# A change to a kernel

A Trainium2 kernel in raw Bass. Each change is traced through the code before it is run; then its result is given, and at the end why.

## The reference

~~~python
import jax, jax.numpy as jnp
from jax import lax
import numpy as np
D_MODEL = 4096
BATCH = 1
SEQ = 256
DEPTH = 1
D_MIX = D_MODEL
W_LRU = D_MIX // 2
W_ATT = D_MIX - W_LRU
LRU_BLOCKS = 16
LRU_BW = W_LRU // LRU_BLOCKS
CONV_W = 4
C_RG = 8.0
N_HEADS = 16
HEAD_DIM = W_ATT // N_HEADS
GRID_W = 64
WIN_R = 8
WIN_C = 16
EPS = 1e-6
D_IN = 2 * W_LRU + 4 * W_ATT
kernel_name = "hybrid_rglru_natten_parallel_heads"
def rms_norm(x, g):
    x32 = x.astype(jnp.float32)
    y = x32 * lax.rsqrt(jnp.mean(x32 * x32, axis=-1, keepdims=True) + EPS)
    return (y * g.astype(jnp.float32)).astype(x.dtype)
def _lin_combine(left, right):
    a_l, b_l = left
    a_r, b_r = right
    return a_l * a_r, a_r * b_l + b_r
def rglru_bidir(xa, conv_w, conv_b, wa, ba, wx, bx, lam):
    B, S, W = xa.shape
    xp = jnp.pad(xa, ((0, 0), (CONV_W // 2, CONV_W - 1 - CONV_W // 2), (0, 0)))
    xc = sum(xp[:, j:j + S] * conv_w[j] for j in range(CONV_W)) + conv_b
    xb = xc.reshape(B, S, LRU_BLOCKS, LRU_BW)
    r = jax.nn.sigmoid((jnp.einsum('bsnk,enkj->ebsnj', xb, wa).reshape(2, B, S, W)
                        + ba[:, None, None]).astype(jnp.float32))
    i = jax.nn.sigmoid((jnp.einsum('bsnk,enkj->ebsnj', xb, wx).reshape(2, B, S, W)
                        + bx[:, None, None]).astype(jnp.float32))
    log_a = -C_RG * r * jax.nn.softplus(-lam.astype(jnp.float32))[:, None, None]
    a = jnp.exp(log_a)
    b = jnp.sqrt(-jnp.expm1(2.0 * log_a)) * (i * xc.astype(jnp.float32)[None])
    _, h_f = lax.associative_scan(_lin_combine, (a[0], b[0]), axis=1)
    _, h_b = lax.associative_scan(_lin_combine, (a[1], b[1]), axis=1, reverse=True)
    return (h_f + h_b).astype(xa.dtype)
def neighbourhood_attention(q, k, v, rpb):
    B, S, H, Dh = q.shape
    rows = S // GRID_W
    kr = min(WIN_R, rows)
    kc = WIN_C
    scale = Dh ** -0.5
    qg = q.reshape(B, rows, GRID_W, H, Dh)
    kg = k.reshape(B, rows, GRID_W, H, Dh)
    vg = v.reshape(B, rows, GRID_W, H, Dh)
    col = jnp.arange(GRID_W)
    c_start = jnp.clip(col - kc // 2, 0, GRID_W - kc)
    col_idx = c_start[:, None] + jnp.arange(kc)
    col_off = col_idx - col[:, None] + (WIN_C - 1)
    def row_block(args):
        r, q_row = args
        r_start = jnp.clip(r - kr // 2, 0, rows - kr)
        row_idx = r_start + jnp.arange(kr)
        ridx = row_idx[:, None, None]
        cidx = col_idx[None]
        kb = kg[:, ridx, cidx]
        vb = vg[:, ridx, cidx]
        row_off = row_idx - r + (WIN_R - 1)
        bias = rpb[:, row_off[:, None, None], col_off[None]]
        bias = jnp.transpose(bias, (0, 2, 1, 3)).astype(jnp.float32)
        s = jnp.einsum('bchd,bkcwhd->bhckw', q_row, kb).astype(jnp.float32) * scale + bias
        p = jax.nn.softmax(s.reshape(B, H, GRID_W, kr * kc), axis=-1)
        p = p.reshape(B, H, GRID_W, kr, kc).astype(v.dtype)
        return jnp.einsum('bhckw,bkcwhd->bchd', p, vb)
    out = lax.map(row_block, (jnp.arange(rows), jnp.moveaxis(qg, 1, 0)))
    return jnp.moveaxis(out, 0, 1).reshape(B, S, H * Dh)
def hybrid_layer(x, cond, norm_g, w_ada, b_ada, w_in, conv_w, conv_b, lru_wa, lru_ba,
                 lru_wx, lru_bx, lru_lambda, rpb, gn_lru, gn_att, w_out):
    B, S, D = x.shape
    mod = cond @ w_ada + b_ada
    shift, scl, gate = jnp.split(mod, 3, axis=-1)
    h = rms_norm(x, norm_g) * (1.0 + scl[:, None]) + shift[:, None]
    p = h @ w_in
    cuts = [W_LRU, 2 * W_LRU, 2 * W_LRU + W_ATT, 2 * W_LRU + 2 * W_ATT, 2 * W_LRU + 3 * W_ATT]
    xa, ga, q, k, v, gb = jnp.split(p, cuts, axis=-1)
    ya = rglru_bidir(xa, conv_w, conv_b, lru_wa, lru_ba, lru_wx, lru_bx, lru_lambda)
    ya = rms_norm(ya, gn_lru) * jax.nn.silu(ga)
    yb = neighbourhood_attention(q.reshape(B, S, N_HEADS, HEAD_DIM),
                                 k.reshape(B, S, N_HEADS, HEAD_DIM),
                                 v.reshape(B, S, N_HEADS, HEAD_DIM), rpb)
    yb = rms_norm(yb, gn_att) * jax.nn.silu(gb)
    y = jnp.concatenate([ya, yb], axis=-1) @ w_out
    return x + gate[:, None] * y
def setup_inputs(seed: int = 0) -> dict:
    key = jax.random.key(seed)
    ks = jax.random.split(key, 20)
    nrm = jax.random.normal
    f32 = jnp.float32
    u = jax.random.uniform(ks[12], (DEPTH, 2, W_LRU), f32, 0.9, 0.999)
    a0 = u ** (1.0 / C_RG)
    return {
        "x": nrm(ks[0], (BATCH, SEQ, D_MODEL), f32),
        "c": nrm(ks[1], (BATCH, D_MODEL), f32),
        "norm_g": 1.0 + 0.01 * nrm(ks[2], (DEPTH, D_MODEL), f32),
        "w_ada": nrm(ks[3], (DEPTH, D_MODEL, 3 * D_MODEL), f32) * (0.5 * D_MODEL ** -0.5),
        "b_ada": 0.01 * nrm(ks[4], (DEPTH, 3 * D_MODEL), f32),
        "w_in": nrm(ks[5], (DEPTH, D_MODEL, D_IN), f32) * D_MODEL ** -0.5,
        "conv_w": nrm(ks[6], (DEPTH, CONV_W, W_LRU), f32) * CONV_W ** -0.5,
        "conv_b": 0.01 * nrm(ks[7], (DEPTH, W_LRU), f32),
        "lru_wa": nrm(ks[8], (DEPTH, 2, LRU_BLOCKS, LRU_BW, LRU_BW), f32) * LRU_BW ** -0.5,
        "lru_ba": 0.01 * nrm(ks[9], (DEPTH, 2, W_LRU), f32),
        "lru_wx": nrm(ks[10], (DEPTH, 2, LRU_BLOCKS, LRU_BW, LRU_BW), f32) * LRU_BW ** -0.5,
        "lru_bx": 0.01 * nrm(ks[11], (DEPTH, 2, W_LRU), f32),
        "lru_lambda": jnp.log(a0) - jnp.log1p(-a0),
        "rpb": 0.1 * nrm(ks[13], (DEPTH, N_HEADS, 2 * WIN_R - 1, 2 * WIN_C - 1), f32),
        "gn_lru": 1.0 + 0.01 * nrm(ks[14], (DEPTH, W_LRU), f32),
        "gn_att": 1.0 + 0.01 * nrm(ks[15], (DEPTH, W_ATT), f32),
        "w_out": nrm(ks[16], (DEPTH, D_MIX, D_MODEL), f32) * D_MIX ** -0.5,
        "final_g": 1.0 + 0.01 * nrm(ks[17], (D_MODEL,), f32),
    }
def reference(x, c, norm_g, w_ada, b_ada, w_in, conv_w, conv_b, lru_wa, lru_ba, lru_wx,
              lru_bx, lru_lambda, rpb, gn_lru, gn_att, w_out, final_g):
    cond = jax.nn.silu(c)
    for l in range(DEPTH):
        x = hybrid_layer(x, cond, norm_g[l], w_ada[l], b_ada[l], w_in[l], conv_w[l], conv_b[l],
                         lru_wa[l], lru_ba[l], lru_wx[l], lru_bx[l], lru_lambda[l], rpb[l],
                         gn_lru[l], gn_att[l], w_out[l])
    return rms_norm(x, final_g)
_drawn_inputs = setup_inputs
def setup_inputs(seed=0):
    import zlib
    import numpy as np
    out = dict(_drawn_inputs(seed))
    spreads = {}
    factors = {'norm_g': 8.0,
     'b_ada': 6.088,
     'conv_b': 8.0,
     'lru_wa': 3.927,
     'lru_ba': 64.0,
     'lru_bx': 64.0,
     'rpb': 7.263,
     'gn_lru': 62.898,
     'gn_att': 62.475,
     'final_g': 31.851}
    for name, (base, spread) in spreads.items():
        noise = np.random.default_rng([zlib.crc32(name.encode()), seed]).standard_normal(out[name].shape)
        drawn = base * np.exp(spread * noise) if base else spread * noise
        out[name] = __import__('jax').numpy.asarray(drawn.astype(out[name].dtype))
    for name, factor in factors.items():
        out[name] = (out[name] * factor).astype(out[name].dtype)
    return out
~~~

## The kernel

This version passes the check below. Parts that the changes do not touch are left out, as marked.

~~~python
from concourse import mybir
import concourse.bass as bass
ALU = mybir.AluOpType
ACT = mybir.ActivationFunctionType
AX = mybir.AxisListType.X
F32 = mybir.dt.float32
F32R = mybir.dt.float32r
P = 128
D = 4096
S = 256
TOK = S // P
W = 2048
# ... lines 13 to 18 left out
ROWS = S // GW
# ... lines 20 to 27 left out
KT = D // P // NSB
SBW = KT * P
CT = 512
NT = D_IN // CT
GK = 2
GPT = KT // GK
WCH = 2
# ... lines 35 to 37 left out
TPI = 3
NI = NT // TPI
API = 8
APS = NI * API
GSB = NT * GPT
NCO = D // CT
# ... lines 44 to 52 left out
def build(nc, x, c, norm_g, w_ada, b_ada, w_in, conv_w, conv_b, lru_wa, lru_ba, lru_wx, lru_bx,
# ... lines 54 to 56 left out
        at = top[0]
# ... lines 58 to 60 left out
    def place(name, shape, at, dt=F32):
        return nc.alloc_sbuf_tensor_at(name, [P] + shape, dt, offset=at)
    def sem(name):
        return nc.alloc_semaphore(name)
    TB = TOK * CT * 4
    at_p = region(NT * TB)
    at_h = region(2 * KT * S * 4)
    at_h32 = region(KT * S * 4 + 32)
    at_xs = region(TOK * SBW * 4)
    at_mod = region(2 * SBW * 4)
    at_wst = region(NW * WCH * GK * CT * 4)
    at_ast = region(NA * SBW * 4)
    at_whi = region(NG * GK * CT * 4)
    at_wlo = region(NG * GK * CT * 4)
    proj = place("proj", [NT, TOK, CT], at_p)
    h_hi = place("h_hi", [KT, S], at_h, F32R)
    h_lo = place("h_lo", [KT, S], at_h + KT * S * 4, F32R)
    xs = place("xs", [TOK, SBW], at_xs)
    h32 = place("h32", [KT, S], at_h32)
    mod = place("mod", [2, SBW], at_mod)
    w_st = place("w_st", [NW, WCH, GK, CT], at_wst)
    a_st = place("a_st", [NA, SBW], at_ast)
    w_hi = place("w_hi", [NG, GK, CT], at_whi, F32R)
    w_lo = place("w_lo", [NG, GK, CT], at_wlo, F32R)
    xfull = place("xfull", [TOK, D], at_p)
    maskfill = place("maskfill", [GW * NH * NRO * GW // P], at_p + GB * TB)
    qkT = place("qkT", [2, S], at_xs)
    prob = place("prob", [2, TOK, S], at_xs + 2048)
    probT = place("probT", [2, S], at_xs + 6144)
    bias = place("bias", [2, TOK, S], at_h32)
    sig = place("sig", [TOK, CT], at_h32 + 4096)
    yB_hi = place("yB_hi", [NH, S], at_p + KB * TB, F32R)
    yB_lo = place("yB_lo", [NH, S], at_p + VB * TB, F32R)
    yA_hi = place("yA_hi", [NB, S], at_p + GA * TB, F32R)
    yA_lo = place("yA_lo", [NB, S], at_p + XB * TB, F32R)
    yA = place("yA", [NB, S], at_p + XB * TB)
    XPAD = S + 4
    xaT = place("xaT", [2, XPAD], at_h)
    gaS = place("gaS", [2, S], at_h + 2080)
    xc = place("xc", [2, 2, S], at_h + 4128)
    hsq = place("hsq", [2, S], at_h + 8224)
    hacc = place("hacc", [2, S], at_h + 10272)
    rv = place("rv", [2, 2, S], at_h + 12320)
    ib = place("ib", [2, 2, S], at_h + 16416)
    wa_ = place("wa_", [2, 2, S], at_h + 20512)
    fing = place("fing", [D], at_h)
    xres = place("xres", [2, TOK, CT], at_h32)
    mod2 = place("mod2", [2, SBW], at_xs)
    at_gw = region(4096)
    gate_wt = [place("gate_wt0", [2, 2, 2, P], at_gw), place("gate_wt1", [2, 2, 2, P], at_p + (GB + 3) * TB)]
# ... lines 111 to 118 left out
    st = place("st", [64], region(256))
    fss = place("fss", [TOK, NCO], region(64))
    mx = place("mx", [2, TOK], region(32))
    es = place("es", [4, TOK], region(32))
    ST_SS, ST_RT, ST_R, ST_EPS, ST_B, ST_BR, ST_A, ST_AR, ST_F, ST_FR = 0, 2, 4, 6, 8, 10, 12, 14, 16, 18
    banks = [nc.alloc_psum_tensor(f"bank{i}", [P, 512], F32) for i in range(8)]
    acc = [banks[0:2], banks[2:4], banks[4:6]]
    side = [banks[6], banks[7], banks[4], banks[5]]
# ... lines 127 to 130 left out
    evac_done, ada_step = sem("evac_done"), sem("ada_step")
    mod_ps, mod_cols, xs_landed, xs_scaled = sem("mod_ps"), sem("mod_cols"), sem("xs_landed"), sem("xs_scaled")
    xT_ps, h32_ready, hh_ready, hl_ready = sem("xT_ps"), sem("h32_ready"), sem("hh_ready"), sem("hl_ready")
    par_landed, par_ps, par_ready, cond_ready = sem("par_landed"), sem("par_ps"), sem("par_ready"), sem("cond_ready")
    consts_ready, x_landed, rstd_ready = sem("consts_ready"), sem("x_landed"), sem("rstd_ready")
# ... lines 136 to 155 left out
        sem("sigc_ready"), sem("xroot_ready"), sem("lam_ready"), sem("elam_ready"), sem("fsum_ready"))
    dve_step, act_step, pool_step = sem("dve_step"), sem("act_step"), sem("pool_step")
    x_v = x.rearrange("b (t p) d -> p (b t) d", p=P)
    out_v = out.rearrange("b (t p) d -> p (b t) d", p=P)
    w_in_v = w_in.rearrange("l (k p) n -> p (l k) n", p=P)
# ... lines 161 to 168 stand in the diff
        if isinstance(t, int):
            v = proj[:, t, :, :]
        else:
            v = proj[:, bass.ds(t, 1), :, :].rearrange("p a t n -> p (a t) n")
        return v if tok is None else v[:, tok, :]
# ... lines 174 to 178 left out
    with block:
        @block.sync
        def _(sp):
            def w_in_chunk(s, i, tile_col, u, half):
# ... lines 183 to 185 left out
                src = w_in_v[:, k0:k0 + WCH * GK, bass.ds(tile_col * CT, CT)]
                if not (isinstance(n, int) and n < NW):
                    sp.wait_ge(lo_ready, n * 2 - 4)
                sp.dma_start(w_st[:, base % NW, :, :, :].rearrange("p a b n -> p (a b) n"), src).then_inc(w_landed[base % NW], 16)
            def ada_dma(n0, i, q, col0):
                n = i * API + (n0 + q)
                j = i * (API // 2) + q // 2
                src = w_ada_v[:, bass.ds(j, 1), col0:col0 + SBW].rearrange("p a n -> p (a n)")
                if not (isinstance(n, int) and n < NA):
                    sp.wait_ge(ada_step, n - (NA - 1))
                sp.dma_start(a_st[:, q % NA, :], src).then_inc(a_landed[q % NA], 16)
            def ada_col(s, q):
                return (D if q % 2 == 1 else 0) + s * SBW
            for q in range(API):
                ada_dma(0, 0, q, ada_col(0, q))
# ... lines 201 to 206 stand in the diff
            def step(s, i, last):
                for n in range(2 * TPI):
                    for q in ada_with(n, last):
                        ada_dma((s + 1) * APS, i, q, ada_col(s + 1, q))
                    if not (s == 0 and isinstance(i, int) and i == 0 and n < NW):
                        w_in_chunk(s, i, i * TPI + n // 2, n // 2, n % 2)
            for s in range(NSB - 1):
                step(s, 0, False)
                with sp.Fori(1, NI - 1) as i:
                    step(s, i, False)
                step(s, NI - 1, True)
            s = NSB - 1
            for t in range(NT):
                for half in range(2):
                    n = 2 * t + half
                    if n == 0:
                        sp.wait_ge(gbias_landed, 16)
                    for q in gate1_with(n):
                        ada_dma(NSB * APS, q // API, q % API, 2 * D + (q % 2) * SBW)
                    w_in_chunk(s, t // TPI, LAST[t], t % TPI, half)
            for n in range(GOUT // WCH):
                tile, half = n // (GPO // WCH), n % (GPO // WCH)
                wc = NSB * NT * 2 + n
                sp.wait_ge(lo_ready, wc * 2 - 4)
                k0 = (W // P if tile < NCO else 0) + half * WCH * GK
                sp.dma_start(w_st[:, wc % NW, :, :, :].rearrange("p a b n -> p (a b) n"),
                             w_out_v[:, k0:k0 + WCH * GK, (tile % NCO) * CT:(tile % NCO + 1) * CT]).then_inc(w_landed[wc % NW], 16)
                for g in range(NB // 2):
                    if n == gate_wt_with(g):
                        if g == 1:
                            sp.wait_ge(yB_lo_r, NH // 2)
                        if g >= 2:
                            sp.wait_ge(gate_ps, 2 * (g - 1))
                        for k, w in enumerate((lru_wa, lru_wx)):
                            for e in range(2):
                                sp.dma_start(gate_wt[g % 2][:, k, e, :, :],
                                             w[0, e, 2 * g:2 * g + 2, :, :].rearrange("n k j -> k n j")).then_inc(gwt_landed[g % 2], 16)
                for q in gate2_with(n):
                    cn = (NSB + 1) * APS + q
                    sp.wait_ge(ada_step, cn - (NA - 1))
                    j = q % (APS // 2)
                    col = 2 * D + (2 + q // (APS // 2)) * SBW
                    sp.dma_start(a_st[:, cn % NA, :], w_ada_v[:, j, col:col + SBW]).then_inc(a_landed[cn % NA], 16)
            for t in range(NCO):
                sp.wait_ge(fin_ready, t + 1)
                sp.dma_start(out_v[:, :, t * CT:(t + 1) * CT], out_tile(t)).then_inc(out_stored, 16)
            sp.wait_ge(out_stored, 16 * NCO)
        @block.gpsimd
        def _(pool):
            steps = [0]
            def link(ins):
                steps[0] += 1
                ins.then_inc(pool_step, 1)
                pool.wait_ge(pool_step, steps[0])
            pool.memset(st[:, ST_EPS:ST_EPS + 1], EPS).then_inc(eps_ready, 1)
            link(pool.memset(ident[:], 0.0))
# ... lines 263 to 281 stand in the diff
            last_c = GW - WIN_C
            n_store = 0
            for ro in range(NRO):
                tab = rpb[0, :, RO0 + ro, :]
                for c0, nc_, tstep, istep, t0, k0 in (
                    (0, HALF, -1, 0, WIN_C - 1, 0),
                    (HALF, last_c + 1, 0, 1, WIN_C - 1 - HALF, 0),
                    (last_c + HALF + 1, HALF - 1, -1, 0, WIN_C - 1 - HALF - 1, last_c),
                ):
                    src = bass.AP(tensor=tab.tensor, offset=tab.offset + t0,
# ... lines 292 to 295 left out
                    pool.dma_start(dst, src).then_inc(img_stored, 16)
                    n_store += 1
            for s in range(1, NSB):
                pool.wait_ge(xT_ps, 4 * s)
                pool.dma_start(xs[:], x_v[:, :, s * SBW:(s + 1) * SBW]).then_inc(xs_landed, 16)
                scale_xs(s)
# ... lines 302 to 304 left out
            pool.dma_start(mod[0:1, :, :].rearrange("p a n -> p (a n)"), b_gate[:, 0:2 * SBW]).then_inc(gbias_landed, 16)
# ... lines 306 to 320 left out
            pool.dma_start(mod2[0:1, :, :].rearrange("p a n -> p (a n)"), b_gate[:, 2 * SBW:4 * SBW]).then_inc(gbias_landed, 16)
            for g in range(NB // 2):
                for e in range(2):
                    pool.wait_ge(ri_ready, 2 * g + e + 1)
                    pool.tensor_tensor(ib[:, e, :, :], ib[:, e, :, :], xc[:, g % 2, :, :], ALU.mult).then_inc(ixc_ready, 1)
                pool.wait_ge(h_ready, g + 1)
                pool.tensor_tensor(hsq[:], rv[:, 0, :, :], rv[:, 0, :, :], ALU.mult).then_inc(hsq_ready, 1)
# ... lines 328 to 332 left out
            pool.dma_start(fing[:], final_g.rearrange("(a n) -> a n", a=1).to_broadcast([P, D])).then_inc(fing_landed, 16)
            for t in range(2):
                pool.dma_start(xres[:, t, :, :], x_v[:, :, t * CT:(t + 1) * CT]).then_inc(xres_landed[t], 16)
            for t in range(NCO):
# ... lines 337 to 340 left out
                for tok in range(TOK):
                    pool.tensor_tensor(o[:, tok, :], o[:, tok, :], gate, ALU.mult).then_inc(pool_step, 1)
# ... lines 343 to 346 left out
                if t + 2 < NCO:
                    pool.wait_ge(t3_ready, t + 1)
                    pool.dma_start(xres[:, t % 2, :, :], x_v[:, :, (t + 2) * CT:(t + 3) * CT]).then_inc(xres_landed[t % 2], 16)
# ... lines 350 to 352 left out
                for tok in range(TOK):
                    ins = pool.tensor_tensor(o[:, tok, :], o[:, tok, :], fing[:, t * CT:(t + 1) * CT], ALU.mult)
                ins.then_inc(t4_ready, 1)
        @block.scalar
        def _(act):
            steps = [0]
            def link(ins):
                steps[0] += 1
                ins.then_inc(act_step, 1)
                act.wait_ge(act_step, steps[0])
            def dma(dst, src):
                act.dma_start(dst, src).then_inc(par_landed, 16)
# ... lines 365 to 367 left out
            dma(r[64:128, 0, :], b_ada[:, 0:2 * D].rearrange("l (n p) -> (l n) p", p=P))
# ... lines 369 to 372 left out
            dma(r[0:32, 2, :], lru_bx.rearrange("l e (n p) -> (l e n) p", p=P))
            dma(r[32:64, 2, :], lru_lambda.rearrange("l e (n p) -> (l e n) p", p=P))
            dma(r[64:80, 2, :], gn_att.rearrange("l (n p) -> (l n) p", p=P))
            act.wait_ge(par_ps, 1)
            act.copy(par[:], side[0][:, 0:NPAR]).then_inc(par_ready, 1)
            act.wait_ge(par_ready, 1)
            act.activation(cond[:], par[:, C_C:C_C + 32], ACT.Sigmoid).then_inc(sigc_ready, 1)
            act.wait_ge(x_landed, 16)
            for tok in range(TOK):
                link(act.activation(xfull[:, tok, :], xfull[:, tok, :], ACT.Square,
                                    accum_out=st[:, ST_SS + tok:ST_SS + tok + 1]))
            act.wait_ge(eps_ready, 1)
            act.activation(st[:, ST_RT:ST_RT + 2], st[:, ST_SS:ST_SS + 2], ACT.Sqrt,
                           bias=st[:, ST_EPS:ST_EPS + 1], scale=1.0 / D).then_inc(xroot_ready, 1)
            act.wait_ge(lam_ready, 1)
            act.activation(tl[:, 1, :], tl[:, 0, :], ACT.Exp, scale=-1.0).then_inc(elam_ready, 1)
            def split_hi(gr, slot_chunk, n_chunk, which, slot_gr, wait_used):
                if which == 0:
                    act.wait_ge(w_landed[slot_chunk], n_chunk)
# ... lines 392 to 394 left out
            def split_h(s, g):
                if s > 0:
                    act.wait_ge(gran_used, s * GSB - GPT + g + 1)
                act.wait_ge(h32_ready, 4 * s + g + 1)
                act.copy(h_hi[:, 2 * g:2 * g + 2, :], h32[:, 2 * g:2 * g + 2, :]).then_inc(hh_ready, 1)
            def step(s, i, first):
                for u in range(TPI):
                    for g in range(GPT):
                        n = u * GPT + g
# ... lines 404 to 407 left out
                        gr = i * (TPI * GPT) + (s * GSB + n)
                        used = not (isinstance(gr, int) and gr < NG)
                        split_hi(gr, c0 % NW, (i * (2 * TPI // NW) + c0 // NW + 1) * 16, n % 2, n % NG, used)
            for s in range(NSB - 1):
                step(s, 0, True)
                with act.Fori(1, NI) as i:
                    step(s, i, False)
            def copy_qkT(h):
# ... lines 416 to 418 left out
                act.copy(qkT[:].rearrange("p a n -> p (a n)"), side[2][:]).then_inc(qkT_ready, 1)
            def exps(h):
                act.wait_ge(s_ready, 2 * h + 2)
                for tok in range(TOK):
                    act.activation(prob[:, h % 2, tok, :], prob[:, h % 2, tok, :], ACT.Exp,
                                   bias=mx[:, h % 2, tok:tok + 1], accum_out=es[:, h % 4, tok:tok + 1]).then_inc(p_ready, 1)
            def copy_probT(h):
                act.wait_ge(pT_ps, h + 1)
                act.wait_ge(o_ps, h) if h >= 1 else None
                act.copy(probT[:].rearrange("p a n -> p (a n)"), side[0][:]).then_inc(pT_ready, 1)
            def scale_o(h):
                act.wait_ge(o_ps, h + 1)
                act.wait_ge(rinv_ready, h + 1)
                for tok in range(TOK):
                    ins = act.activation(head(QB, h, tok), side[1][:, tok * P:(tok + 1) * P], ACT.Copy,
# ... lines 434 to 439 left out
            def norm_B():
                act.wait_ge(o_ready, NH)
                for tok in range(TOK):
                    link(act.activation(proj[:, VB:VB + 4, tok, :], proj[:, QB:QB + 4, tok, :], ACT.Square,
                                        accum_out=st[:, ST_B + tok:ST_B + tok + 1]))
                act.activation(st[:, ST_BR:ST_BR + 2], st[:, ST_B:ST_B + 2], ACT.Sqrt,
                               bias=st[:, ST_EPS:ST_EPS + 1], scale=1.0 / W).then_inc(rB_ready, 1)
            def yB_upper(r):
                act.wait_ge(yBT_ps, r + 1)
                for k in range(2):
                    n = 2 * r + k
                    ins = act.activation(yB_hi[:, n, :], side[2 + r % 2][:, k * S:(k + 1) * S], ACT.Copy,
# ... lines 452 to 476 left out
            def lru_transposed(g):
# ... lines 478 to 482 left out
                act.copy(xaT[:, :, 2:2 + S], side[0][:].rearrange("p (k n) -> p k n", k=2)).then_inc(xaT_ready, 1)
            def lru_gate_sigmoid(g):
# ... lines 485 to 487 left out
                act.activation(gaS[:], side[2][:].rearrange("p (k n) -> p k n", k=2), ACT.Sigmoid).then_inc(gsig_ready, 1)
            def lru_sigmoids(g, e):
                act.wait_ge(gate_ps, 2 * g + e + 1)
                if g >= 1:
                    act.wait_ge(y_ready, g)
                    act.wait_ge(hsq_ready, g)
                for k in range(2):
                    n = e * NB + 2 * g + k
                    act.activation(rv[:, e, k, :], side[1][:, k * S:(k + 1) * S], ACT.Sigmoid,
                                   bias=par[:, C_BA + n:C_BA + n + 1]).then_inc(r_ready, 1)
                    ins = act.activation(ib[:, e, k, :], side[3][:, k * S:(k + 1) * S], ACT.Sigmoid,
                                         bias=par[:, C_BX + n:C_BX + n + 1])
                ins.then_inc(ri_ready, 1)
# ... lines 501 to 517 left out
            def norm_A():
                act.wait_ge(ssA_ps, 1)
                act.activation(st[:, ST_AR:ST_AR + 2], side[0][:, 0:2], ACT.Sqrt,
                               bias=st[:, ST_EPS:ST_EPS + 1], scale=1.0 / W).then_inc(rA_ready, 1)
            def gate_copy(n):
                act.wait_ge(gate_bc_ps, n + 1)
                m = mod if n < 4 else mod2
                act.copy(m[:, (n % 4) // 2, (n % 2) * CT:(n % 2 + 1) * CT], side[1 + n % 3][:]).then_inc(gate_ready, 1)
            def squares(t):
                act.wait_ge(t3_ready, t + 1)
                for tok in range(TOK):
                    if t + tok > 0:
                        act.wait_ge(fss_ready, 2 * t + tok)
                    act.activation(side[0][:], out_tile(t)[:, tok, :], ACT.Square,
                                   accum_out=fss[:, tok, t:t + 1]).then_inc(fss_ready, 1)
            for g in range(GOUT):
                for n in range(NB // 2):
                    k = g - LRU_STEP * n
                    if k == 4:
# ... lines 537 to 545 stand in the diff
                    if k == LRU_Y + 3:
                        yA_upper(n)
                if g == NORM_A_AT + 3:
                    norm_A()
                for n in range(NCO):
                    if g == gate_bc_at(n) + 3:
# ... lines 552 to 558 left out
            act.activation(st[:, ST_FR:ST_FR + 2], st[:, ST_F:ST_F + 2], ACT.Sqrt,
                           bias=st[:, ST_EPS:ST_EPS + 1], scale=1.0 / D).then_inc(rF_ready, 1)
        @block.vector
        def _(dve):
            steps = [0]
            def link(ins):
                steps[0] += 1
                ins.then_inc(dve_step, 1)
                dve.wait_ge(dve_step, steps[0])
            dve.wait_ge(sigc_ready, 1)
            dve.tensor_tensor(cond[:], cond[:], par[:, C_C:C_C + 32], ALU.mult).then_inc(cond_ready, 1)
            dve.wait_ge(cond_ready, 1)
            lam = par[:, C_LAM:C_LAM + 32]
            dve.scalar_tensor_tensor(out=tl[:, 0, :], in0=lam, scalar=-1.0, in1=lam, op0=ALU.mult, op1=ALU.max).then_inc(lam_ready, 1)
            def ada(n, slot, n_land, acc_t, which, cnd, first, back):
                dve.wait_ge(a_landed[slot], n_land)
                if first:
                    dve.tensor_scalar(acc_t[:, which, :], a_st[:, slot, :], cnd, None, ALU.mult).then_inc(ada_step, 1)
                    return
                dve.wait_ge(ada_step, n - (back - 1))
                dve.scalar_tensor_tensor(out=acc_t[:, which, :], in0=a_st[:, slot, :], scalar=cnd,
                                         in1=acc_t[:, which, :], op0=ALU.mult, op1=ALU.add).then_inc(ada_step, 1)
            def ada_in(s, i, q):
                n = i * API + (s * APS + q)
                j = i * (API // 2) + q // 2
                first = isinstance(i, int) and i == 0 and q < 2
                if first and s > 0:
                    dve.wait_ge(mod_ps, s)
                cnd = cond[:, j:j + 1] if isinstance(j, int) else cond[:, bass.ds(j, 1)]
                ada(n, q % NA, (i * (API // NA) + ((s * APS + q) // NA + 1)) * 16, mod, 1 - q % 2, cnd, first, 2)
# ... lines 589 to 592 left out
            def split_h(s, g):
                dve.wait_ge(hh_ready, 4 * s + g + 1)
                dve.tensor_tensor(h_lo[:, 2 * g:2 * g + 2, :], h32[:, 2 * g:2 * g + 2, :],
                                  h_hi[:, 2 * g:2 * g + 2, :].bitcast(F32), ALU.subtract).then_inc(hl_ready, 1)
            def evac(s, t, tile, buf):
                n = t + s * NT
                dve.wait_ge(gran_used, n * GPT + GPT)
                if s > 0:
                    dve.wait_ge(evac_done, n - (NT - 1) if s < NSB - 1 else NT * (NSB - 1))
                for tok in range(TOK):
                    if s == 0:
                        ins = dve.tensor_copy(proj_at(tile, tok), acc[buf][tok][:])
                    else:
                        ins = dve.tensor_tensor(proj_at(tile, tok), proj_at(tile, tok), acc[buf][tok][:], ALU.add)
                ins.then_inc(evac_done, 1)
            def mod_columns(s):
                dve.wait_ge(mod_ps, s + 1)
                b0 = s * KT
                link(dve.tensor_tensor(mcols[:, 2, :], side[0][:, 0:KT], par[:, C_BSC + b0:C_BSC + b0 + KT], ALU.add))
                dve.tensor_tensor(mcols[:, 1, :], side[0][:, KT:2 * KT], par[:, C_BSH + b0:C_BSH + b0 + KT], ALU.add).then_inc(mod_cols, 1)
                dve.scalar_tensor_tensor(out=mcols[:, 0, :], in0=mcols[:, 2, :], scalar=1.0,
                                         in1=par[:, C_NG + b0:C_NG + b0 + KT], op0=ALU.add, op1=ALU.mult).then_inc(mod_cols, 1)
                dve.wait_ge(mod_cols, 2 * s + 2)
            def modulate(s, r):
                dve.wait_ge(xT_ps, 4 * s + r + 1)
                if r == 0 and s > 0:
# ... lines 619 to 632 stand in the diff
            dve.wait_ge(elam_ready, 1)
            link(dve.tensor_scalar(sr, y, 2.0, None, ALU.add))
            link(dve.reciprocal(sr, sr))
            link(dve.tensor_tensor(sr, sr, y, ALU.mult))
            link(dve.tensor_tensor(s2, sr, sr, ALU.mult))
            link(dve.tensor_scalar(pl, s2, 1.0 / 19, None, ALU.mult))
            for k in (17, 15, 13, 11, 9, 7, 5, 3):
                link(dve.scalar_tensor_tensor(out=pl, in0=pl, scalar=1.0 / k, in1=s2, op0=ALU.add, op1=ALU.mult))
            link(dve.scalar_tensor_tensor(out=pl, in0=pl, scalar=1.0, in1=sr, op0=ALU.add, op1=ALU.mult))
            link(dve.tensor_scalar(s2, lam, -1.0, 0.0, ALU.mult, ALU.max))
            link(dve.scalar_tensor_tensor(out=pl, in0=pl, scalar=2.0, in1=s2, op0=ALU.mult, op1=ALU.add))
            dve.tensor_scalar(coef[:, 0, :], pl, C_RG / 2, None, ALU.mult).then_inc(coef_ready, 1)
            dve.tensor_scalar(coef[:, 1, :], pl, -C_RG, None, ALU.mult).then_inc(coef_ready, 1)
# ... lines 646 to 648 left out
            def step(s, i, first, last):
                for u in range(TPI):
                    for g in range(GPT):
                        n = u * GPT + g
                        if first and n == 1 and s > 0:
                            modulate(s, 3)
# ... lines 655 to 663 stand in the diff
                        if last and n in (10, 11):
                            modulate(s + 1, n - 9)
                        c0 = s * NT * 2 + n // 2
                        split_lo(i * (TPI * GPT) + (s * GSB + n), c0 % NW, n % 2, n % NG)
                    if first and u == 0:
                        if s == 0:
                            dve.wait_ge(rstd_ready, 1)
# ... lines 671 to 675 left out
            for s in range(NSB - 1):
                step(s, 0, True, False)
                with dve.Fori(1, NI - 1) as i:
                    step(s, i, False, False)
                step(s, NI - 1, False, True)
            def add_bias(h):
# ... lines 682 to 685 left out
                dve.scalar_tensor_tensor(out=prob[:, h % 2, :, :], in0=side[3][:].rearrange("p (t n) -> p t n", t=TOK),
                                         scalar=SCALE, in1=bias[:, h % 2, :, :], op0=ALU.mult, op1=ALU.add).then_inc(s_ready, 1)
                dve.wait_ge(s_ready, 2 * h + 1)
                link(dve.tensor_reduce(mx[:, h % 2, :], prob[:, h % 2, :, :], AX, ALU.max))
                dve.tensor_scalar(mx[:, h % 2, :], mx[:, h % 2, :], -1.0, None, ALU.mult).then_inc(s_ready, 1)
# ... lines 691 to 693 left out
            def gate_z(t):
                dve.wait_ge(sig_ready, t + 1)
                link(dve.tensor_tensor(sig[:], sig[:], proj[:, GB + t, :, :], ALU.mult))
                dve.tensor_tensor(proj[:, GB + t, :, :], sig[:], proj[:, QB + t, :, :], ALU.mult).then_inc(z_ready, 1)
            def yB_lower(r):
                dve.wait_ge(yB_hi_r, r + 1)
                for k in range(2):
                    n = 2 * r + k
                    ins = dve.scalar_tensor_tensor(out=yB_lo[:, n, :], in0=side[2 + r % 2][:, k * S:(k + 1) * S],
                                                   scalar=par[:, C_GNA + n:C_GNA + n + 1],
                                                   in1=yB_hi[:, n, :].bitcast(F32), op0=ALU.mult, op1=ALU.subtract)
                ins.then_inc(yB_lo_r, 1)
            s = NSB - 1
            for g in range(GSB):
                t = g // GPT
# ... lines 709 to 713 left out
                for q in half_of(gate1_with(g // 2), g % 2):
                    if q < 2:
                        dve.wait_ge(gbias_landed, 16)
                    ada(NSB * APS + q, q % NA, ((NSB * APS + q) // NA + 1) * 16, mod, q % 2, cond[:, q // 2:q // 2 + 1], False, 2)
# ... lines 718 to 729 left out
                if g % GPT == GPT - 1:
# ... lines 731 to 734 left out
            def convolve(g, k):
# ... lines 736 to 739 left out
                for j in range(CONV_W):
                    n = C_CW + j * NB + b
                    src = xaT[:, k, j:j + S]
# ... lines 743 to 745 left out
                    else:
                        ins = dve.scalar_tensor_tensor(out=xc[:, g % 2, k, :], in0=src, scalar=par[:, n:n + 1],
# ... lines 748 to 752 left out
            def gate_silu(g):
                dve.wait_ge(gsig_ready, g + 1)
                dve.tensor_tensor(gaS[:], gaS[:], side[2][:].rearrange("p (k n) -> p k n", k=2), ALU.mult).then_inc(gaS_ready, 1)
            def flat(t):
                return t[:].rearrange("p e k n -> p (e k n)")
            def decay(g):
                dve.wait_ge(v_ready, g + 1)
                dve.wait_ge(ixc_ready, 2 * g + 2)
                dve.scalar_tensor_tensor(out=flat(ib), in0=flat(wa_), scalar=1.0, in1=flat(ib), op0=ALU.add,
                                         op1=ALU.mult).then_inc(b_ready, 1)
                dve.scalar_tensor_tensor(out=flat(wa_), in0=flat(wa_), scalar=1.0, in1=flat(rv), op0=ALU.add,
                                         op1=ALU.mult).then_inc(m_ready, 1)
            def inputs(g):
                dve.wait_ge(m_ready, g + 1)
                dve.tensor_scalar(wa_[:], wa_[:], -1.0, 1.0, ALU.mult, ALU.add).then_inc(a_ready, 1)
                dve.wait_ge(sq_ready, g + 1)
                dve.wait_ge(b_ready, 2 * g + 1)
                dve.tensor_tensor(ib[:], ib[:], rv[:], ALU.mult).then_inc(b_ready, 1)
            def scans(g):
                dve.wait_ge(b_ready, 2 * g + 2)
                dve.wait_ge(a_ready, g + 1)
                for k in range(2):
                    dve.tensor_tensor_scan(rv[:, 0, k, :], wa_[:, 0, k, :], ib[:, 0, k, :], 0.0, ALU.mult, ALU.add).then_inc(scan_ready, 1)
                    dve.tensor_tensor_scan(rv[:, 1, k, ::-1], wa_[:, 1, k, ::-1], ib[:, 1, k, ::-1], 0.0,
                                           ALU.mult, ALU.add).then_inc(scan_ready, 1)
                dve.wait_ge(scan_ready, 4 * g + 4)
                dve.tensor_tensor(rv[:, 0, :, :], rv[:, 0, :, :], rv[:, 1, :, :], ALU.add).then_inc(h_ready, 1)
            def gated(g):
# ... lines 781 to 784 left out
                for k in range(2):
                    b = 2 * g + k
                    ins = dve.scalar_tensor_tensor(out=yA[:, b, :], in0=rv[:, 0, k, :],
# ... lines 788 to 794 left out
            def evac_out(o):
# ... lines 796 to 801 left out
                if o == NCO:
                    dve.wait_ge(rA_ready, 1)
                    link(dve.reciprocal(st[:, ST_AR:ST_AR + 2], st[:, ST_AR:ST_AR + 2]))
                if o >= NCO:
                    dve.wait_ge(evac_done, NSB * NT + o - NCO + 1)
                for tok in range(TOK):
                    if o < NCO:
                        ins = dve.tensor_scalar(t[:, tok, :], acc[o % 2][tok][:], st[:, ST_BR + tok:ST_BR + tok + 1], None, ALU.mult)
                    else:
                        ins = dve.scalar_tensor_tensor(out=t[:, tok, :], in0=acc[o % 2][tok][:],
                                                       scalar=st[:, ST_AR + tok:ST_AR + tok + 1], in1=t[:, tok, :],
                                                       op0=ALU.mult, op1=ALU.add)
                ins.then_inc(evac_done, 1)
            for g in range(GOUT):
                for n in range(NB // 2):
# ... lines 817 to 821 left out
                    if k == LRU_G1 + 5:
                        decay(n)
                    if k == LRU_G1 + 6:
# ... lines 825 to 831 left out
                for q in half_of(gate2_with(g // 2), g % 2):
                    if q == 0:
                        dve.wait_ge(gbias_landed, 32)
                    cn, j = (NSB + 1) * APS + q, q % (APS // 2)
                    ada(cn, cn % NA, (cn // NA + 1) * 16, mod2, q // (APS // 2), cond[:, j:j + 1], False, 1)
                if g == GPT - 1:
# ... lines 838 to 843 left out
            dve.tensor_reduce(st[:, ST_F:ST_F + 2], fss[:], AX, ALU.add).then_inc(fsum_ready, 1)
            dve.wait_ge(rF_ready, 1)
            link(dve.reciprocal(st[:, ST_FR:ST_FR + 2], st[:, ST_FR:ST_FR + 2]))
            for t in range(NCO):
                dve.wait_ge(t4_ready, t + 1)
                for tok in range(TOK):
                    ins = dve.tensor_scalar(out_tile(t)[:, tok, :], out_tile(t)[:, tok, :],
                                            st[:, ST_FR + tok:ST_FR + tok + 1], None, ALU.mult)
                ins.then_inc(fin_ready, 1)
        @block.tensor
        def _(pe):
            pe.wait_ge(consts_ready, 2)
            pe.wait_ge(par_landed, 16 * 10)
            pe.transpose(side[0][:, 0:P], par_rows[:, 0, :], ident[:])
            pe.transpose(side[0][:, P:2 * P], par_rows[:, 1, :], ident[:])
            pe.transpose(side[0][:, 2 * P:NPAR], par_rows[0:NPAR - 2 * P, 2, :],
                         ident[0:NPAR - 2 * P, 0:NPAR - 2 * P]).then_inc(par_ps, 1)
            def granule(slot, up, low, k0, buf, first, last, gr):
                pe.wait_ge(lo_ready, gr + 1)
                for k in range(GK):
                    for tok in range(TOK):
# ... lines 865 to 868 left out
                        ins = pe.matmul(acc[buf][tok][:], ll, w_hi[:, slot, k, :], start=False, stop=last and k == GK - 1)
                ins.then_inc(gran_used, 1)
            def mod_sums(s):
                pe.wait_ge(ada_step, APS * (s + 1))
                if s == 0:
                    pe.wait_ge(par_ready, 1)
                else:
                    pe.wait_ge(h32_ready, 4 * s)
                for k in range(2 * KT):
                    ins = pe.matmul(side[0][:, k:k + 1], mod[:, k // KT, (k % KT) * P:(k % KT + 1) * P], ones[:, 0:1],
                                    start=True, stop=True)
# ... lines 880 to 897 stand in the diff
                    if not (isinstance(n, int) and n < 3):
                        pe.wait_ge(evac_done, n - 2)
                    for g in range(GPT):
                        if first and u == 0:
                            pe.wait_ge(hl_ready, 4 * s + g + 1)
                        n = u * GPT + g
                        if last and n == 4:
                            mod_sums(s + 1)
                            transpose_x(s + 1, 0)
                        if last and n in (7, 8, 10):
                            transpose_x(s + 1, (7, 8, 10).index(n) + 1)
                        gr = i * (TPI * GPT) + (s * GSB + n)
                        granule((u * GPT + g) % NG, h_hi, h_lo, GK * g, u, g == 0, g == GPT - 1, gr)
            for s in range(NSB - 1):
                step(s, 0, True, False)
                with pe.Fori(1, NI - 1) as i:
                    step(s, i, False, False)
                step(s, NI - 1, False, True)
            def transpose_qk(h):
# ... lines 917 to 922 left out
                for a, part in enumerate((QB, KB)):
                    for tok in range(TOK):
                        ins = pe.transpose(side[2][:, a * S + tok * P:a * S + (tok + 1) * P], head(part, h, tok), ident[:])
                ins.then_inc(qkT_ps, 1)
            def scores(h):
# ... lines 928 to 930 left out
                for tok in range(TOK):
                    ins = pe.matmul(side[3][:, tok * S:(tok + 1) * S], qkT[:, 0, tok * P:(tok + 1) * P], qkT[:, 1, :],
                                    start=True, stop=True)
                ins.then_inc(s_ps, 1)
            def transpose_p(h):
# ... lines 936 to 938 left out
                for kt in range(2):
                    for tok in range(TOK):
                        ins = pe.transpose(side[0][:, kt * S + tok * P:kt * S + (tok + 1) * P],
                                           prob[:, h % 2, tok, kt * P:(kt + 1) * P], ident[:])
                ins.then_inc(pT_ps, 1)
            def p_times_v(h):
# ... lines 945 to 947 left out
                for tok in range(TOK):
                    for kt in range(2):
                        ins = pe.matmul(side[1][:, tok * P:(tok + 1) * P], probT[:, kt, tok * P:(tok + 1) * P],
                                        head(VB, h, kt), start=(kt == 0), stop=(kt == 1))
                ins.then_inc(o_ps, 1)
            def transpose_yB(r):
# ... lines 954 to 958 left out
                for k in range(2):
                    for tok in range(TOK):
                        ins = pe.transpose(side[2 + r % 2][:, k * S + tok * P:k * S + (tok + 1) * P],
# ... lines 962 to 964 left out
            for g in range(GSB):
                t = g // GPT
# ... lines 967 to 983 left out
            def transpose_lru(g, part, bank, done):
# ... lines 985 to 992 left out
                for k in range(2):
                    for tok in range(TOK):
                        b = (2 * g + k) % 4
                        ins = pe.transpose(side[bank][:, k * S + tok * P:k * S + (tok + 1) * P],
                                           proj[:, part + g // 2, tok, b * P:(b + 1) * P], ident[:])
                ins.then_inc(done, 1)
            def lru_gates(g, e):
# ... lines 1000 to 1003 left out
                for k in range(2):
                    bank = side[(1, 3)[k]]
                    for n in range(2):
                        ins = pe.matmul(bank[:, n * S:(n + 1) * S], gate_wt[g % 2][:, k, e, n, :], xc[:, g % 2, n, :],
                                        start=True, stop=True)
                ins.then_inc(gate_ps, 1)
            def sum_squares_A():
                pe.wait_ge(hacc_ready, NB // 2)
                pe.wait_ge(xaT_ready, NB // 2)
                for tok in range(TOK):
                    for k in range(2):
                        ins = pe.matmul(side[0][:, tok:tok + 1], hacc[:, k, tok * P:(tok + 1) * P], ones[:, 0:1],
                                        start=(k == 0), stop=(k == 1))
                ins.then_inc(ssA_ps, 1)
            def gate_broadcast(n):
                if n == 0:
                    pe.wait_ge(ada_step, (NSB + 1) * APS)
                    pe.wait_ge(ri_ready, NB)
                    pe.wait_ge(gaS_ready, NB // 2)
                if n == 4:
                    pe.wait_ge(ada_step, (NSB + 1) * APS + APS // 2)
                if n == 6:
                    pe.wait_ge(ada_step, (NSB + 2) * APS)
# ... lines 1027 to 1029 left out
                pe.matmul(side[1 + n % 3][:], ones[:], m[:, (n % 4) // 2, (n % 2) * CT:(n % 2 + 1) * CT],
                          start=True, stop=True).then_inc(gate_bc_ps, 1)
            for g in range(GOUT):
                for n in range(NB // 2):
# ... lines 1034 to 1038 left out
                    if k in (LRU_G0, LRU_G1):
                        lru_gates(n, int(k > LRU_G0))
# ... lines 1041 to 1059 left out
def pT_at(h): return exps_at(h) + 2
def copy_probT_at(h): return pT_at(h) + 3
def pv_at(h): return copy_probT_at(h) + 1
def rinv_at(h): return pv_at(h) + 1
def scale_o_at(h): return pv_at(h) + 3
GATE_AT = scale_o_at(NH - 1) + 1
# ... lines 1066 to 1079 stand in the diff
    return chunks[cut:] if second else chunks[:cut]
def gate1_with(n):
    return list(range(4 * n // 3, min(4 * (n + 1) // 3, APS)))
def gate_wt_with(g):
    return 3 * g if g < 2 else (LRU_STEP * (g - 2) + LRU_G1 + 12) // 2
def gate2_with(n):
    at = [min(APS, max(0, k - 3) * APS // (GOUT // WCH - 8)) for k in (n, n + 1)]
    return list(range(*at))
_OUT = ((1, S, D), 'float32')
# ... lines 1089 to 1104 left out
~~~

## The check

Each version is built for the chip and then run in the instruction-level simulator with its race detector on. The run must end, and the outputs must be finite and agree with the reference within bounds. A version can fail by a data race, a semaphore race, a deadlock, NaN or inf, wrong values, a read of memory that it has not written, or a refusal by the build. The simulator fills memory that was never written with NaN and refuses most reads of bytes that still belong to an earlier tile.

## Change 1, to the kernel above

~~~diff
--- before.py
+++ after.py
@@ -161,8 +161,8 @@
     w_ada_v = w_ada.rearrange("l (k p) n -> p (l k) n", p=P)
     w_out_v = w_out.rearrange("l (k p) n -> p (l k) n", p=P)
     b_gate = b_ada[:, 2 * D:3 * D]
-    def gran_of_tile(t):
-        return GPT * t
+    def xT_bank(s, r):
+        return (side[1], banks[2], banks[3], banks[4])[r] if s == 0 else side[(r + 1) % 2]
     def chunk_wait(eng, wc_slot, n):
         eng.wait_ge(w_landed[wc_slot], n)
     def proj_at(t, tok=None):
@@ -201,6 +201,8 @@
                 if q == NA - 1:
                     for n in range(NW):
                         w_in_chunk(0, 0, n // 2, n // 2, n % 2)
+                    sp.wait_ge(par_landed, 16 * 10)
+                    sp.dma_start(xfull[:], x_v).then_inc(x_landed, 16)
             with sp.Fori(1, NI) as i:
                 for q in range(API):
                     ada_dma(0, i, q, ada_col(0, q))
@@ -263,19 +265,21 @@
             pool.affine_select(out=ident[:], in_=ident[:], compare_op=ALU.not_equal, fill=1.0, base=0,
                                pattern=[[-1, P]], channel_multiplier=1).then_inc(consts_ready, 1)
             pool.memset(ones[:], 1.0).then_inc(consts_ready, 1)
-            pool.dma_start(xfull[:], x_v).then_inc(x_landed, 16)
-            pool.dma_start(xs[:], x_v[:, :, 0:SBW]).then_inc(xs_landed, 16)
             pool.memset(maskfill[:], MASK).then_inc(mask_set, 1)
+            def scale_xs(s):
+                if s == 0:
+                    pool.wait_ge(rstd_ready, 1)
+                else:
+                    pool.wait_ge(xs_landed, 16 * s)
+                for tok in range(TOK):
+                    src = xfull[:, tok, 0:SBW] if s == 0 else xs[:, tok, :]
+                    pool.tensor_scalar(xs[:, tok, :], src, st[:, ST_R + tok:ST_R + tok + 1], None,
+                                       ALU.mult).then_inc(xs_scaled, 1)
+            scale_xs(0)
             pool.wait_ge(mask_set, 1)
+            pool.wait_ge(ada_step, APS)
             pool.dma_start(bias_img.rearrange("c h r k -> (c h r k)").rearrange("(p n) -> p n", p=P),
                            maskfill[:]).then_inc(mask_stored, 16)
-            def scale_xs(s):
-                pool.wait_ge(xs_landed, 16 * (s + 1))
-                pool.wait_ge(rstd_ready, 1)
-                for tok in range(TOK):
-                    pool.tensor_scalar(xs[:, tok, :], xs[:, tok, :], st[:, ST_R + tok:ST_R + tok + 1], None,
-                                       ALU.mult).then_inc(xs_scaled, 1)
-            scale_xs(0)
             pool.wait_ge(mask_stored, 16)
             img = bias_img
             HALF = WIN_C // 2
@@ -537,9 +541,9 @@
                         lru_transposed(n)
                     if k == LRU_GA + 4:
                         lru_gate_sigmoid(n)
-                    if k in (LRU_G0 + 4, LRU_G1 + 4):
-                        lru_sigmoids(n, int(k > LRU_G0 + 4))
-                    if k == LRU_G1 + 4:
+                    if k in (LRU_G0 + 5, LRU_G1 + 4):
+                        lru_sigmoids(n, int(k > LRU_G0 + 5))
+                    if k == LRU_G1 + 5:
                         lru_decay(n)
                     if k == LRU_G1 + 6:
                         lru_root(n)
@@ -619,14 +623,17 @@
                     dve.wait_ge(hl_ready, 4 * s)
                 for k in range(2):
                     n = 2 * r + k
-                    ins = dve.tensor_scalar(h32[:, n, :], side[(r + 1) % 2][:, k * S:(k + 1) * S],
+                    ins = dve.tensor_scalar(h32[:, n, :], xT_bank(s, r)[:, k * S:(k + 1) * S],
                                             mcols[:, 0, n:n + 1], mcols[:, 1, n:n + 1], ALU.mult, ALU.add)
                 ins.then_inc(h32_ready, 1)
             for q in range(API):
                 ada_in(0, 0, q)
+            with dve.Fori(1, NI // 2) as i:
+                for q in range(API):
+                    ada_in(0, i, q)
             dve.wait_ge(xroot_ready, 1)
             dve.reciprocal(st[:, ST_R:ST_R + 2], st[:, ST_RT:ST_RT + 2]).then_inc(rstd_ready, 1)
-            with dve.Fori(1, NI) as i:
+            with dve.Fori(NI // 2, NI) as i:
                 for q in range(API):
                     ada_in(0, i, q)
             y, sr, s2, pl = (tl[:, k, :] for k in (1, 2, 3, 4))
@@ -655,9 +662,8 @@
                         if first and n < 3:
                             for k in ((0, 1), (2,), (3,))[n]:
                                 split_h(s, k)
-                        if g % 2 == 0:
-                            for q in ada_with(n // 2, last):
-                                ada_in(s + 1, i, q)
+                        for q in half_of(ada_with(n // 2, last), g % 2):
+                            ada_in(s + 1, i, q)
                         if last and n == 7:
                             mod_columns(s + 1)
                             modulate(s + 1, 0)
@@ -880,18 +886,18 @@
                 ins.then_inc(mod_ps, 1)
             def transpose_x(s, r):
                 pe.wait_ge(xs_scaled, 2 * (s + 1))
-                if r == 1:
+                if r == 1 and s > 0:
                     pe.wait_ge(mod_cols, 2 * s + 2)
-                if r >= 2:
+                if r >= 2 and s > 0:
                     pe.wait_ge(h32_ready, 4 * s + r - 1)
                 for k in range(2):
                     for tok in range(TOK):
-                        ins = pe.transpose(side[(r + 1) % 2][:, k * S + tok * P:k * S + (tok + 1) * P],
+                        ins = pe.transpose(xT_bank(s, r)[:, k * S + tok * P:k * S + (tok + 1) * P],
                                            xs[:, tok, (2 * r + k) * P:(2 * r + k + 1) * P], ident[:])
                 ins.then_inc(xT_ps, 1)
-            mod_sums(0)
             for r in range(4):
                 transpose_x(0, r)
+            mod_sums(0)
             def step(s, i, first, last):
                 for u in range(TPI):
                     n = i * TPI + (s * NT + u)
@@ -1066,14 +1072,14 @@
 NORM_B_AT = GATE_AT + 2
 yBT_AT = GATE_AT + 1
 LRU_STEP = 7
-LRU_G0, LRU_G1 = 5, 8
+LRU_G0, LRU_G1 = 5, 9
 LRU_GA = 7
 LRU_Y = LRU_G1 + 7
 NORM_A_AT = (NB // 2 - 1) * LRU_STEP + LRU_Y + 4
 def evac_at(o): return (o + 1) * GPO + 3
 def gate_bc_at(n): return NCO * GPO + (10 + n if n < 4 else 41 + (n - 4) if n < 6 else 58 + (n - 6))
 def ada_with(n, last):
-    share = (4, 4, 0, 0, 0, 0) if last else (2, 1, 1, 2, 1, 1)
+    share = (3, 3, 2, 0, 0, 0) if last else (2, 1, 1, 2, 1, 1)
     return list(range(sum(share[:n]), sum(share[:n + 1])))
 def half_of(chunks, second):
     cut = (len(chunks) + 1) // 2
~~~

### Trace

1. The diff in order.
   - `gran_of_tile` is replaced by `xT_bank(s, r)`: side[1], banks[2], banks[3], banks[4] for s=0, the old alternation otherwise.
   - SP: the `xfull` load moves here, behind `par_landed` 160.
   - Pool: the `xfull` and first `xs` loads leave; `scale_xs(0)` reads `xfull` and writes `xs`; the mask store waits on `ada_step` APS; later waits become `16 * s`.
   - ACT: the sigmoid slots and `lru_decay` slot shift.
   - DVE: `modulate` uses `xT_bank`; the `ada_in` loop is split around `rstd_ready`; `ada_in` is spread with `half_of`.
   - PE: `transpose_x`'s waits on `mod_cols` and `h32_ready` apply only for s>0; `mod_sums(0)` goes after the transposes.
   - Constants: `LRU_G1` 8 to 9; the `ada_with` last share becomes (3,3,2,0,0,0).

2. Sizes. D_IN = 12288, so NT = 24, NI = 8, API = 8, APS = 64. Four `transpose_x` calls with two blocks each give KT = 8, so NSB = 4, SBW = 1024, GPT = 4.

3. PSUM banks for s=0. Could banks[2], banks[3] (acc[1]) or banks[4] (acc[2][0]) be overwritten by granules before `modulate(0, r)` has read them? Tile u=0 accumulates in banks 0 and 1. Its granules carry `pe.wait_ge(hl_ready, 4 * s + g + 1)`, reaching 4 at g=3. hl 4 needs hh 4, which needs `h32_ready` 4, so all four modulates have finished. u=1 writes banks 2 and 3 after that, and u=2 writes bank 4 later. The banks are safe.

4. PE waits at s=1. `mod_sums(1)` waits `h32_ready` 4 before writing side[0], and the r=0 transpose into side[1] follows it on the same queue, so the s=0 read of side[1] is over. r=1 waits `mod_cols` 4; r=2 waits 5; r=3 waits 6. The chain is intact. At s=0 `mod_sums(0)` writes side[0], whose parameter columns ACT has copied by `par_ready`, which it waits for.

5. Start-up cycles. SP waits `par_landed` 160 after the first NA column loads; the ten parameter DMAs are ACT's first work, so that wait ends, and 160 is the complete total. ACT needs `par_ps`; PE needs `consts_ready` 2, which Pool issues before it blocks on `rstd_ready`. DVE runs `ada_in` for i=0 and i=1..3, then waits `xroot_ready`, which needs `x_landed` (issued before SP's Fori) and `eps_ready`. The remaining passes i=4..7 bring `ada_step` to 64, which Pool's mask store wants. No cycle appears.

6. `xs_landed`. With the first load gone, the s=1 load brings 16 and `scale_xs(1)` waits 16; s=2 waits 32; s=3 waits 48. The counts agree. The s=1 load waits `xT_ps` 4, after the transposes have read `xs`.

7. What does `xfull` hold when Pool reads it? The new source is `src = xfull[:, tok, 0:SBW] if s == 0 else xs[:, tok, :]`. Pool first waits `rstd_ready` 1. That comes from DVE's reciprocal, behind `xroot_ready`, behind ACT's Sqrt. Before that Sqrt, ACT executes `act.activation(xfull[:, tok, :], xfull[:, tok, :], ACT.Square, accum_out=...)` for both tokens, each closed by `link`. Output and input are the same `xfull[:, tok, :]`, so the whole row of 4096 values is replaced by squares. By the Trainium skill's ScalarE page, ACTIVATE computes func(scale * in + bias), with the accumulator output as an addition, so the elementwise result is stored too.

8. Could some line restore x? The one `xfull` load is the SP DMA, before the squares. The hunks do not touch the ACT activation, and the removed `pool.dma_start(xs[:], x_v[:, :, 0:SBW])` was what supplied unsquared x for s=0. So Pool writes xs = x² · rstd for columns 0 to 1023. An element x = -2 with rstd near 1 becomes +4 where -2 belongs; x = 0.1 becomes 0.01. Every schedule gives this, because the read is ordered after the squares.

9. Where does it go? The transposes put it in xT banks 7, 2, 3 and 4, `modulate(0, r)` scales and shifts it into `h32`, and the granules of s=0 add a quarter of the contraction into all 24 projection tiles. The squares are all non-negative with a heavy tail, so the error in each projection is of the order of the signal. q, k, v, xa and both gates are affected. The final norm does not undo it, and `norm_g`, with its factor of 8, amplifies h. All values remain finite.

10. Is reading `xfull` racy as well? tok 0's slice lies in bytes 0 to 4095 of `at_p` (tile 0), and tok 1's at 16384 (tile 4). The first evacuations wait `gran_used`, which follows PE's wait on `xs_scaled` 2. It is ordered; only the content is wrong.

11. `maskfill` is read later now. Its bytes are the GB tiles. The guard before the evacuation there, if any, would be in left-out lines after `dve.wait_ge(rstd_ready, 1)`; nothing is concluded from it.

12. `ada_with` last: shares 3, 3, 2 total 8 as before. `half_of` places the last two at n=4 and n=5. PE's `mod_sums(s+1)` before granule 4 waits for DVE's n=5 chunk. DVE reaches it after `split_lo` of granule 4; the wait in it is left out. SP follows the same shares.

13. LRU. Sigmoids fall at k=10 (e=0) and 13 (e=1), `lru_decay` at 14, root at 15, DVE `decay` at 14. `int(k > LRU_G0 + 5)` gives 0 and 1. For n=7 the last `yA_upper` is at 49+19 = 68, before the granule with its blocks at 71 when GPO is 8. The order holds on the printed lines.

14. Weighing: the banks, the semaphore counts and the start-up order close. The certain fault is step 7: the first quarter of the normalised input is built from squared x. No printed line stops the run earlier, so the forecast is a complete, finite run with outputs outside the bounds. The unseen `maskfill` guard leaves a small chance of a race first.

Verdict before the run: it gives wrong values (chance of passing: 3 in 100).

### Result

The version gave wrong values.

~~~text
output 0 (1, 256, 4096): relative error 1.345e+00 (under 2e-2 is asked for); farthest at (0, 75, 3676): 372.4936218261719 for -162.3170166015625
~~~

## Trying a fix

Step 7 found it: squared `xfull` reaching `xs` fits relative error 1.345e+00, with 372.49 against -162.32 at (0, 75, 3676). A repair must save unsquared columns before ACT; copying into `xs` needs neither a second load nor scratch whose left-out users are unknown.

~~~diff
--- before.py
+++ after.py
@@ -134,4 +134,5 @@
     par_landed, par_ps, par_ready, cond_ready = sem("par_landed"), sem("par_ps"), sem("par_ready"), sem("cond_ready")
     consts_ready, x_landed, rstd_ready = sem("consts_ready"), sem("x_landed"), sem("rstd_ready")
+    xs_copied = sem("xs_copied")
     coef_ready, eps_ready = sem("coef_ready"), sem("eps_ready")
     mask_set, mask_stored, img_stored = sem("mask_set"), sem("mask_stored"), sem("img_stored")
@@ -269,10 +270,11 @@
             def scale_xs(s):
                 if s == 0:
+                    pool.wait_ge(x_landed, 16)
+                    pool.tensor_copy(xs[:], xfull[:, :, 0:SBW]).then_inc(xs_copied, 1)
                     pool.wait_ge(rstd_ready, 1)
                 else:
                     pool.wait_ge(xs_landed, 16 * s)
                 for tok in range(TOK):
-                    src = xfull[:, tok, 0:SBW] if s == 0 else xs[:, tok, :]
-                    pool.tensor_scalar(xs[:, tok, :], src, st[:, ST_R + tok:ST_R + tok + 1], None,
+                    pool.tensor_scalar(xs[:, tok, :], xs[:, tok, :], st[:, ST_R + tok:ST_R + tok + 1], None,
                                        ALU.mult).then_inc(xs_scaled, 1)
             scale_xs(0)
@@ -383,4 +385,5 @@
             act.activation(cond[:], par[:, C_C:C_C + 32], ACT.Sigmoid).then_inc(sigc_ready, 1)
             act.wait_ge(x_landed, 16)
+            act.wait_ge(xs_copied, 1)
             for tok in range(TOK):
                 link(act.activation(xfull[:, tok, :], xfull[:, tok, :], ACT.Square,
~~~

Pool copies columns 0 to 1023 after the load lands, and ACT squares only after that copy, so `xs` holds x. `rstd_ready` follows ACT's work and therefore orders the in-place scaling after the copy. Pool has already issued `eps_ready` and `consts_ready`, and the load does not need Pool, so no cycle appears. The added semaphore and a second value error hidden by the large first one are the remaining risks; both look small. Chance of passing: 90 in 100.

The patched version passed the check.

The run confirms the repair: all outputs are in bounds, though the patched version was not run on a chip. It cures the fault, since Pool saves unsquared values before ACT is let through. It gives up scaling straight from `xfull`, and it makes ACT's squares wait for Pool's copy. The try's statement that a repair must save the columns before ACT is too strict: the Square's output operand is another place to mend, given free scratch. No run tested the LRU and bank hunks alone.

## Why change 1 failed

The deciding rule comes from the code and the ScalarE skill page: an ACTIVATE stores func(scale·in+bias), and the accumulator output comes in addition to that store. In the passing kernel the same in-place square was harmless, because the removed `pool.dma_start(xs[:], x_v[:, :, 0:SBW])` supplied x separately. The semaphore chain orders the read after the squares on every schedule, so a chip would compute the same wrong values (not run).

The trace in hindsight. The forecast was right, and by the real cause. Step 7 decided it, by following `rstd_ready` back to the in-place Square; step 8 closed it by finding no later load of x. The result settles that the run ended with finite outputs. The patched version passes while leaving `maskfill`, the banks and the new slots as they were, so the points examined in steps 3 to 6 and 11 to 13 raised no objection in the simulator. Step 11 and part of step 12 rested on left-out lines and said so.

To carry over. When a change drops a load and takes the data from another buffer already holding it, check every write to that buffer before the new read, including the elementwise output of an ACTIVATE kept only for its `accum_out`.
